# A change to a kernel

A Trainium2 kernel in raw Bass. Each change is traced through the code before it is run; then its result is given, and at the end why.

## The inputs

From the reference program:

~~~python
D_MODEL = 2048
BATCH = 1
SEQ = 256
DEPTH = 2
D_MIX = D_MODEL
EPS = 1e-6
SWA_HEAD_DIM = 64
SWA_HEADS = D_MIX // 2 // SWA_HEAD_DIM
SWA_KV_HEADS = 4
SWA_GROUP = SWA_HEADS // SWA_KV_HEADS
SWA_WIDTH = SWA_HEADS * SWA_HEAD_DIM
SWA_KV_WIDTH = SWA_KV_HEADS * SWA_HEAD_DIM
WINDOW = 128
ROT_DIM = SWA_HEAD_DIM // 4
ROPE_THETA = 500000.0
SG_WIDTH = D_MIX // 4
SG_GROUPS = 8
SG_GROUP_DIM = SG_WIDTH // SG_GROUPS
SG_CHUNK = 128
GLA_HEADS = 4
GLA_WIDTH = D_MIX // 4
GLA_DV = GLA_WIDTH // GLA_HEADS
GLA_DK = GLA_DV // 2
GLA_KEY_WIDTH = GLA_HEADS * GLA_DK
GLA_GATE_RANK = 16
GLA_GATE_TAU = 16.0
GLA_CHUNK = 64
IN_SIZES = (SWA_WIDTH, SWA_KV_WIDTH, SWA_KV_WIDTH,
            SG_WIDTH, SG_WIDTH,
            GLA_KEY_WIDTH, GLA_KEY_WIDTH, GLA_WIDTH,
            GLA_GATE_RANK,
            D_MIX)
IN_PROJ_WIDTH = SWA_WIDTH + 2 * SWA_KV_WIDTH + 2 * SG_WIDTH + 2 * GLA_KEY_WIDTH + GLA_WIDTH + GLA_GATE_RANK + D_MIX
CHUNK = 64
Q_BLOCK = 128
HA = 8
HB = 4
def setup_inputs(seed=0):
    out = dict(first_inputs(seed))
    for name, value in second_inputs(seed + 1).items():
        if name != "x":
            out[name + "_2"] = value
    return out
def setup_inputs(seed=0):
    import zlib
    import numpy as np
    out = dict(_drawn_inputs(seed))
    spreads = {}
    factors = {'swa_sinks': 7.861,
     'sg_ln_g': 6.328,
     'sg_ln_b': 8.0,
     'gla_b_gate': 3.141,
     'gla_norm_g': 2.973,
     'attn_norm_2': 3.655,
     'q_a_norm_2': 8.0,
     'kv_a_norm_2': 8.0,
     'lambda_q1_2': 7.929,
     'lambda_q2_2': 3.064,
     'lambda_k2_2': 3.648,
     'diff_subln_2': 5.616,
     'rel_bias_2': 7.268,
     'final_norm_2': 2.797}
    for name, (base, spread) in spreads.items():
        noise = np.random.default_rng([zlib.crc32(name.encode()), seed]).standard_normal(out[name].shape)
        drawn = base * np.exp(spread * noise) if base else spread * noise
        out[name] = __import__('jax').numpy.asarray(drawn.astype(out[name].dtype))
    for name, factor in factors.items():
        out[name] = (out[name] * factor).astype(out[name].dtype)
    return out
~~~

## The kernel

This version passes the check below. Parts that the changes do not touch are left out, as marked.

~~~python
from contextlib import ExitStack
import math
import numpy as np
import concourse.bass as bass
from concourse import mybir
F32 = mybir.dt.float32
F32R = mybir.dt.float32r
I32 = mybir.dt.int32
ACT = mybir.ActivationFunctionType
ALU = mybir.AluOpType
AX = mybir.AxisListType
P = 128
TOK = 2
# ... lines 14 to 18 left out
RAW_SLOTS = 10
SPLIT_SLOTS = 4
AHEAD = 2
TAIL = 4
GROUP = 1024
COLS = 512
LINE = 512
HD = 64
QH, KVH = 16, 4
C_Q, C_K, C_V, C_SU, C_SV, C_CQ, C_CK, C_CV, C_CG, C_Z = 0, 1024, 1280, 1536, 2048, 2560, 2816, 3072, 3584, 3600
# ... lines 29 to 33 left out
C_CQ2, C_CKV, C_KR, C_QB, C_KB, C_VB, C_QC, C_KC, C_VC = 0, 384, 512, 576, 1088, 1600, 2112, 2624, 3136
W2 = 3648
HA, NOPE, ROPE, VA = 8, 128, 64, 128
# ... lines 37 to 89 left out
    def __call__(self, sem, by=1):
# ... lines 91 to 96 left out
def weight_products():
# ... lines 98 to 104 left out
    yield "z1", "w_in", 1, 0, KC, C_Z, D, COLS
    yield "out1", "w_out", 1, 0, KC, 0, D, COLS
    tile = W2 // 8
# ... lines 108 to 115 stand in the diff
        for h in range(2):
            yield f"up{l}{h}", "w_up_2", l, 0, KC, h * UPC, UPC, 2 * P
            yield f"down{l}{h}", "w_down_2", l, h * UPC // P, UPC // P, 0, D, COLS
def per_group(width):
    return max(1, GROUP // width)
def group_major(w, k0, chunks, col0, ncols, width):
# ... lines 122 to 127 stand in the diff
        self.name, self.w, self.chunks, self.width, self.lhs = name, w, chunks, width, lhs
        self.kind = name.rstrip("01")
        self.layer = int(name[len(self.kind)])
        self.tiles = ncols // width
        self.col0, self.lhs0, self.evac, self.swept, self.pinned = col0, lhs0, evac, swept, pinned
# ... lines 133 to 135 left out
        self.groups = [(k, min(per, chunks - k)) for k in range(0, chunks, per)]
    def steps(self):
        tiles, groups = range(self.tiles), range(len(self.groups))
# ... lines 139 to 144 left out
def build(nc, io):
    ctx = ExitStack()
    with ctx:
        cursor = [(nc.sbuf_base + 63) // 64 * 64]
        made = {}
        def at(name, shape, dt, offset):
            made[name] = nc.alloc_sbuf_tensor_at(name, shape, dt, offset=offset)
            return made[name]
        def words(shape):
            return int(np.prod(shape[1:]))
        def sb(name, shape, dt=F32):
# ... lines 156 to 158 left out
        class Area:
            def __init__(self, start):
                self.start = self.end = start
            def __call__(self, name, shape, dt=F32):
                t = at(name, shape, dt, self.end)
                self.end += (4 * words(shape) + 31) // 32 * 32
                return t
# ... lines 166 to 173 left out
        stat = sb("stat", [P, 64])
# ... lines 175 to 187 left out
        w_lo = at("w_lo", [P, RAW_SLOTS, GROUP], F32R, cursor[0] - 4 * RAW_SLOTS * GROUP)
        def blocks(ring, slot, cnt, width):
            return ring[:, slot, 0:cnt * width].rearrange("p (c n) -> p c n", n=width)
        w_hi = sb("w_hi", [P, SPLIT_SLOTS, GROUP], F32R)
        def hi_blocks(slot, cnt, width):
            pitch = (width + 3) // 4 * 4
            return blocks(w_hi, slot, cnt, pitch)[:, :, 0:width]
        hf = sb("hf", [P, 2, 2, 2 * P])
        work_at = cursor[0]
        A1 = Area(work_at)
# ... lines 198 to 216 left out
        A1k = Area(A1.end)
# ... lines 218 to 229 left out
        out_sb = proj
        oc = gle[:, :, :, :].rearrange("p a b n -> p (a b n)")
# ... lines 232 to 241 stand in the diff
        k_rope = at("k_rope", [P, TOK, 2, ROPE], F32, A2.end - 4 * 2 * COLS)
        bias_d = A2("bias_d", [P, 4, 2 * P])
# ... lines 244 to 258 stand in the diff
        dtmp = A2v("dtmp", [P, 2, P])
        A2m = Area(work_at)
# ... lines 261 to 264 left out
        A3 = Area(hT_at)
        frow = A3("frow", [P, D])
# ... lines 267 to 273 stand in the diff
            return ctx.enter_context(nc.semaphore(name))
        raw_landed = [sem(f"raw_landed{i}") for i in range(RAW_SLOTS)]
        class S:
# ... lines 277 to 284 left out
            hi_ready = sem("hi_ready")
            group_read = sem("group_read")
            group_multiplied = sem("group_multiplied")
            act_evacuated = sem("act_evacuated")
# ... lines 289 to 293 left out
            act_step = sem("act_step")
            dve_step = sem("dve_step")
            pool_step = sem("pool_step")
            lhs_hi = sem("lhs_hi")
            lhs_ready = sem("lhs_ready")
            squares_ready = sem("squares_ready")
            var_ready = sem("var_ready")
            rstd_ready = sem("rstd_ready")
# ... lines 302 to 324 left out
            final_ready = sem("final_ready")
            mla_done = sem("mla_done")
# ... lines 327 to 332 stand in the diff
            late_ready = sem("late_ready")
            v_ready = sem("v_ready")
# ... lines 335 to 340 left out
        jobs = {}
# ... lines 342 to 344 left out
        group_at = []
# ... lines 346 to 382 left out
        hT = (hT_hi, hT_lo)
# ... lines 384 to 391 left out
        def product(name, lhs, **how):
            _, _, _, chunks, col0, ncols, width = shapes[name]
            return Job(name, io[f"w_{name}"], chunks, ncols, width, lhs, col0=col0, **how)
# ... lines 395 to 398 left out
        parts += [(product("in1", hT, swept=True), [0] + pace(22, 16)),
                  (product("rest1", hT), pace(16, 48)),
                  (product("z1", hT), pace(16, 32)),
                  (product("out1", hT, evac="dve", tail=TAIL), ())]
        cT = (cT_hi, cT_lo)
# ... lines 404 to 410 stand in the diff
                    product(f"down{l}{h}", (uT_hi, uT_lo), evac="dve", tail=TAIL if l == DEPTH - 1 and h else 0))])]
        plan(*parts, mods=mods)
# ... lines 413 to 418 left out
        def lead(name, *steps, first=0, at=lead_at):
            for b, L in enumerate(steps):
                at.setdefault(L, []).append((jobs[name], first + b))
        def after(name, *steps):
            return [jobs[name].L + k for k in steps]
# ... lines 424 to 426 left out
        lead("in1", *after("in1", 0, 5, 8, 11, 14, 17, 20), first=1)
        lead("c20", *after("c20", 0, 1, 2, 3, 4, 5, 6), first=1)
        for q, name in enumerate(("inb0", "inc0", "ind0")):
# ... lines 430 to 436 stand in the diff
            lead(f"up{l}0", *after(f"up{l}0", -4, -3, -2, -1, 0, 1, 3, 4))
        lead("c21", *after("c21", -8, -7, -6, -5, -4, -3, 3, 4))
        led = {job.name for at in (lead_first, lead_at) for steps in at.values() for job, _ in steps}
        y_at = {L: (l, k) for l in range(DEPTH) for k, L in enumerate(after(f"out{l}", -9, -5, 1))}
        ups = [jobs[f"up{l}{h}"] for l in range(DEPTH) for h in range(2)]
# ... lines 442 to 445 left out
        def ahead(jobs_):
            groups = list(each_group(jobs_))
            upto = 0
            for q, group in enumerate(groups):
                end = min(q + AHEAD + 1, len(groups))
                yield (*group, [(job, j, L) for job, i, j, L in groups[upto:end]])
                upto = end
        def take(steps, k):
            for _ in range(k):
                next(steps)
        def finish(steps):
            for _ in steps:
                pass
        def shares(weights):
            return [sum(weights[:k + 1]) / sum(weights) for k in range(len(weights))]
        class Walk:
            def __init__(self, *steps):
                self.steps, self.at = steps, 0
            def upto(self, L):
                while self.at < L:
# ... lines 466 to 471 stand in the diff
                    self.upto(first + int((last - first) * share))
                    next(mixer)
                finish(mixer)
        def pinned(job, i):
            return job.pinned and i == job.turns
        def bank(job, i, t):
            if job.swept and i == 2 or pinned(job, i):
                return 4 + t
            return 2 * ((job.T + i) % 2) + t
# ... lines 481 to 493 left out
            def slots(self, l):
                return (len(self.prep) + 1) // 2 + len(self.groups) + self.lags[l]
        def repeat(ap, times):
            return ap.unsqueeze(1).broadcast_to([ap.shape[0], times, ap.shape[-1]])
        def spread(ap, times):
            return ap.unsqueeze(2).broadcast_to([ap.shape[0], ap.shape[-1], times])
        def flat(ap):
            return ap.rearrange("p h n -> p (h n)")
        def head_pairs(src, col, stride, width, heads, dst):
            return [([(0, P, flat(dst[:, h:h + 2]))],
                     [src[:, t, col + (h + a) * stride:col + (h + a) * stride + width]
                      for a in range(2) for t in range(TOK)]) for h in range(0, heads, 2)]
# ... lines 506 to 518 left out
        swa.prep = head_pairs(proj, C_Q, P, P, QH // 2, q1T)
# ... lines 520 to 523 left out
        mla = Mixer(HA, VA, (NOPE + ROPE) ** -0.5, (probs2[:, 0], probs2[:, 1]), probs2T, padded=lambda l: (S.rope_padded, 2 * (l + 1)))
        mla.q = lambda h: qaT[:, h]
        mla.k = lambda h: kaT[:, h]
        def mla_scores(t, hs):
            n = slice(t * P, (t + 1) * P)
            out = []
            for j in range(0, len(hs), 2):
                out.append((j, 2, qrT[:, hs[j] // 2, n], krT[:, :, 0:(t + 1) * P], True, False))
                out += [(j + a, 1, qaT[:, hs[j + a], n], kaT[:, hs[j + a], 0:(t + 1) * P].unsqueeze(1), False, a == 1)
# ... lines 533 to 546 stand in the diff
        dif.q = lambda u: qaT[:, u // 2]
        dif.k = lambda u: kaT2[:, u // 2]
        dif.scores = lambda t, hs: paired(dif, t, hs)
        dif.v = lambda u, kk: proj2[:, kk, C_VB + (u // 2) * P:C_VB + (u // 2 + 1) * P]
        dif.prep = head_pairs(proj2, C_QB, P, P, 4, qaT)
        dif.prep += [(halves(kaT2, h), [proj2[:, t, C_KB + (h + a) * P:C_KB + (h + a + 1) * P]
                                        for a in range(2) for t in range(TOK)]) for h in range(0, 4, 2)]
        dif.masks = lambda t, hs: [(j, j + 2, repeat(bias_d[:, hs[j] // 2, (1 - t) * P:], 2)) for j in range(0, len(hs), 2)]
        dif.out = lambda t, u: proj2[:, t, C_QB + (u // 2) * P:C_QB + (u // 2 + 1) * P]
        chk = Mixer(4, P, P ** -0.5, (probs2[:, 0], probs2[:, 1]), probs2T)
        chk.q = lambda h: qaT[:, h]
        chk.k = lambda h: kaT[:, h]
        chk.scores = lambda t, hs: own(chk, t, hs)
        chk.v = lambda h, kk: proj2[:, kk, C_VC + h * P:C_VC + (h + 1) * P]
        chk.prep = head_pairs(proj2, C_QC, P, P, 4, qaT) + head_pairs(proj2, C_KC, P, P, 4, kaT)
        chk.masks = lambda t, hs: [(0, len(hs), bias_c[:, hs[0]:hs[0] + len(hs), (1 - t) * P:])]
        chk.out = lambda t, hs: proj2[:, t, C_QC + hs[0] * P:C_QC + (hs[-1] + 1) * P].rearrange("p (h d) -> p h d", d=P)
# ... lines 564 to 584 left out
        def rows_value(block, l, part=None):
            if block == 1:
                return 16 * ROWS1 * (l + 1)
# ... lines 588 to 599 stand in the diff
            if half == 1:
                eng.wait_ge(S.dve_evacuated, jobs[f"oc{l}"].E + 4)
            elif l:
                eng.wait_ge(S.dve_evacuated, jobs[f"down{l - 1}1"].E + 4)
# ... lines 604 to 606 left out
        def _(sp):
# ... lines 608 to 611 left out
            for G, (src, size) in enumerate(loads):
                slot = G % RAW_SLOTS
                if G >= RAW_SLOTS:
                    before = G - RAW_SLOTS
                    if before in multiplied_of:
                        sp.wait_ge(S.group_multiplied, multiplied_of[before])
                    else:
                        sp.wait_ge(S.group_read, before + 1)
# ... lines 620 to 692 left out
        def _(act):
            n = Tally()
            def link(ins):
                ins.then_inc(S.act_step, 1)
                act.wait_ge(S.act_step, n(S.act_step))
            def hi(job, j, L):
                G = group_at[L]
                act.wait_ge(raw_landed[G % RAW_SLOTS], 16 * (G // RAW_SLOTS + 1))
                if L >= SPLIT_SLOTS:
                    act.wait_ge(S.group_multiplied, L - SPLIT_SLOTS + 1)
                c, w = job.groups[j][1], job.width
                act.activation(hi_blocks(L % SPLIT_SLOTS, c, w), blocks(raw, G % RAW_SLOTS, c, w), ACT.Copy
                               ).then_inc(S.hi_ready, 1)
            def evacuate(job, i):
                act.wait_ge(S.group_multiplied, tile_multiplied(job, i))
                kind, l = job.kind, job.layer
                if kind == "ina":
# ... lines 710 to 712 left out
                    a.then_inc(S.act_evacuated, 1)
                    return
                if kind in ("in", "rest"):
                    c0, c1 = job.col0 + i * job.width, job.col0 + (i + 1) * job.width
# ... lines 717 to 719 left out
                    for k, (t, a, b, g) in enumerate(pieces):
                        ins = act.activation(proj[:, t, a:b], ps[:, bank(job, i, t), a - c0:b - c0],
                                             ACT.Gelu_apprx_tanh if g else ACT.Copy)
                        if k < len(pieces) - 1:
# ... lines 724 to 741 stand in the diff
                        dst, scale = proj2[:, t, c:c + job.width], stat[:, 8 + t:9 + t]
                    a = act.activation(dst, src, f, scale=scale)
                    a.then_inc(S.act_evacuated if t else S.act_step, 1)
                n(S.act_step)
            def split_bank(dst, b, scale=None, bias=None, layer=None):
# ... lines 747 to 750 left out
                if u >= 2:
                    act.wait_ge(S.lhs_ready, u - 1)
                src = ps[:, 6 + (n.so_far(S.act_bank_filled) - 1) % 2]
                if scale is None:
                    act.activation(hf[:, u % 2].rearrange("p c n -> p (c n)"), src, ACT.Copy).then_inc(S.act_bank_drained, 1)
# ... lines 756 to 765 left out
                act.activation(dst[:, 2 * b:2 * b + 2], hf[:, u % 2], ACT.Copy).then_inc(S.lhs_hi, 1)
# ... lines 767 to 785 left out
            def tail(job, t):
                if job.kind == "out":
                    if t == 0:
                        act.wait_ge(S.out_scaled, job.layer + 1)
                    else:
                        if job.layer == 0:
                            x_squares(0)
                        act.wait_ge(S.group_multiplied, job.L + job.tiles * len(job.groups))
# ... lines 794 to 810 left out
            def split(job, b):
                l = job.layer
                if job.kind in ("ina", "inb", "inc", "ind", "in"):
# ... lines 814 to 820 stand in the diff
                else:
                    split_bank(hT_hi, b)
            def wide():
                prev = None
                for job, i, j, L, splits in ahead(order):
# ... lines 826 to 841 left out
                    last = len(job.groups) - 1
# ... lines 843 to 885 left out
            def gla(l):
# ... lines 887 to 895 left out
                for lev in range(1, LEVELS + 2):
# ... lines 897 to 899 left out
                    act.activation(f(glf[:, lev % 2]), f(gle[:, lev % 2]), ACT.Exp, scale=-1.0 / 16).then_inc(S.gla_factor, 1)
# ... lines 901 to 903 left out
            def mixers1(l):
                if l == 0:
                    d = jobs["ind0"]
                    act.wait_ge(S.group_multiplied, d.L + d.tiles * len(d.groups))
# ... lines 908 to 915 left out
                if l == 0:
                    act.wait_ge(S.dve_evacuated, d.E + 6)
# ... lines 918 to 923 left out
                yield from gla(l)
            def mla_steps(l):
# ... lines 926 to 931 stand in the diff
                yield
                yield
            def chk_steps(l):
                yield
                yield from attention(chk, l)
# ... lines 937 to 942 left out
            walk = Walk(wide())
            for l in range(DEPTH):
                walk.upto(jobs["in1"].L if l else 0)
                if l == 0:
                    for i in range(D // COLS):
                        square_sums(i, x, probs[:, 0, 0:COLS])
                    act.wait_ge(S.rstd_ready, 1)
# ... lines 950 to 956 left out
                first, last, slots = mix1(l)
# ... lines 958 to 960 left out
            for l in range(DEPTH):
                c2, oc_, up = (jobs[name] for name in (f"c2{l}", f"oc{l}", f"up{l}0"))
# ... lines 963 to 972 left out
                act.wait_ge(S.act_evacuated, c2.E + 2)
                for j, (t, c0, c1) in enumerate(((0, C_CQ2, C_CKV), (1, C_CQ2, C_CKV), (0, C_CKV, C_KR), (1, C_CKV, C_KR))):
# ... lines 975 to 986 stand in the diff
            walk.upto(state["L"])
            act.wait_ge(S.columns_ready, TOK)
            act.wait_ge(S.rstd_ready, rstd_value(DEPTH, 1))
            act.activation(fx[:, 1, 0:FINAL], fx[:, 1, 0:FINAL], ACT.Copy, scale=stat[:, 9:10]).then_inc(S.late_ready, 1)
# ... lines 991 to 993 left out
        def _(dve):
            n = Tally()
            def link(ins):
                ins.then_inc(S.dve_step, 1)
                dve.wait_ge(S.dve_step, n(S.dve_step))
            def lo(job, j, L):
                dve.wait_ge(S.hi_ready, L + 1)
                c, w, s = job.groups[j][1], job.width, L % SPLIT_SLOTS
                r = group_at[L] % RAW_SLOTS
                dve.tensor_tensor(blocks(w_lo, r, c, w), blocks(raw, r, c, w), hi_blocks(s, c, w).bitcast(F32),
                                  ALU.subtract).then_inc(S.group_read, 1)
# ... lines 1005 to 1199 left out
            def rstd():
                dve.wait_ge(S.rstd_ready, n.so_far(S.var_ready))
            def rotate(heads_at, cos, sin, half, tmp, out_at=None):
                t1, t2 = heads_at(0, half), heads_at(half, 2 * half)
                a, b, c, d = tmp
                dve.tensor_tensor(a, t1, cos, ALU.mult)
                dve.tensor_tensor(b, t2, sin, ALU.mult)
                dve.tensor_tensor(c, t2, cos, ALU.mult)
                link(dve.tensor_tensor(d, t1, sin, ALU.mult))
                out_at = out_at or heads_at
                dve.tensor_tensor(out_at(0, half), a, b, ALU.subtract)
                return dve.tensor_tensor(out_at(half, 2 * half), c, d, ALU.add)
# ... lines 1212 to 1368 left out
            def gla(l):
# ... lines 1370 to 1399 left out
                for t in range(TOK):
                    b = dve_bank()
                    drained(dve.tensor_copy(oc[:, t * COLS:(t + 1) * COLS], ps[:, b]))
# ... lines 1403 to 1422 left out
                yield from gla(l)
            def mla_steps(l):
# ... lines 1425 to 1436 stand in the diff
                    link(rotate(lambda a, b: kr[:, a:b], cos, sin, 32, [v[:, 0:32] for v in tmp]))
# ... lines 1438 to 1443 stand in the diff
            def dif_steps(l, lam_init):
                yield from attention(dif, l)
                yd = [proj2[:, t, C_QB:C_QB + 4 * P].rearrange("p (h d) -> p h d", h=4) for t in range(TOK)]
                for t in range(TOK):
                    sq = probs2[:, t].rearrange("p (h d) -> p h d", h=4)
                    link(dve.tensor_tensor(sq, yd[t], yd[t], ALU.mult))
                    link(dve.tensor_reduce(stat[:, 4 * t:4 * t + 4], sq, AX.X, ALU.add))
                variance([(0, 8, P)])
                yield
                rstd()
                dve.wait_ge(S.rows_landed, rows_value(2, l))
                for t in range(TOK):
                    link(dve.tensor_tensor(yd[t], yd[t], spread(stat[:, 8 + 4 * t:12 + 4 * t], P), ALU.mult))
                    dve.scalar_tensor_tensor(out=yd[t], in0=yd[t], scalar=1.0 - lam_init, in1=repeat(subln[:], 4),
                                             op0=ALU.mult, op1=ALU.mult).then_inc(S.yd_ready, 1)
                yield
            def chk_steps(l):
                dve.wait_ge(S.rows_landed, rows_value(2, l))
                link(dve.tensor_tensor(bias_c[:], bias_c[:], repeat(K["chunk"], 4), ALU.add))
                yield
                yield from attention(chk, l)
# ... lines 1465 to 1498 left out
            for l in range(DEPTH):
# ... lines 1500 to 1520 left out
                dve.wait_ge(S.group_read, mod_at[l, 3 * KC - 1, 1] + 1)
# ... lines 1522 to 1525 left out
                for i in range(D // COLS):
# ... lines 1527 to 1530 left out
                    drained(dve.tensor_copy(gp[i], ps[:, b]))
# ... lines 1532 to 1536 left out
            for l in range(DEPTH):
                lam_init = 0.8 - 0.6 * math.exp(-0.3 * l)
                c2, up = jobs[f"c2{l}"], jobs[f"up{l}0"]
                walk.upto(c2.L + (2 if l else 11))
                x_variance()
# ... lines 1542 to 1557 stand in the diff
                rstd()
                dve.tensor_tensor(stat[:, 56:58], stat[:, 8:10], stat[:, 8:10], ALU.mult).then_inc(S.rstd_squared, 1)
            walk.upto(state["L"])
        @block.tensor
        def _(pe):
# ... lines 1563 to 1575 left out
            def transposes(sources, rows=P):
                b = act_bank()
                for j, s in enumerate(sources):
                    mm = pe.transpose(ps[0:rows, b, j * P:(j + 1) * P], s, ident)
                mm.then_inc(S.act_bank_filled, 1)
            def multiply(job, i, j, L, led_to):
# ... lines 1582 to 1584 left out
                elif j == 0 and T >= 2 and not pinned(job, i):
# ... lines 1586 to 1588 left out
                    pe.wait_ge(S.act_evacuated if before.evac == "act" else S.dve_evacuated,
                               before.E + T - 2 - before.T + 1)
                if job.kind == "up":
                    turned_product(job, i, j, L, led_to).then_inc(S.group_multiplied, 1)
# ... lines 1593 to 1598 stand in the diff
                mm = group_product(job, i, j, L, (0,), led_to)
                if j == len(job.groups) - 1:
                    mm.then_inc(S.first_token, 1)
                    for back in reversed(range(job.tail)):
                        group_product(job, i, j - back, L - back, (1,)).then_inc(S.group_multiplied, 1)
            def group_product(job, i, j, L, tokens, led_to=None):
                hi, lo = job.lhs
                k0, cnt = job.groups[j]
# ... lines 1607 to 1609 left out
                terms = [(c, t, ps[:, bank(job, i, t), 0:job.width]) for c in range(cnt) for t in tokens]
                wh = hi_blocks(L % SPLIT_SLOTS, cnt, job.width)
                wl = blocks(w_lo, group_at[L] % RAW_SLOTS, cnt, job.width)
                def rows(v, c, t):
                    return v[:, job.lhs0 + k0 + c, t * P:(t + 1) * P]
                pe.wait_ge(S.hi_ready, L + 1)
                if led_to:
                    pe.wait_ge(S.lhs_hi, led_to[0])
                for c, t, o in terms:
                    pe.matmul(o, rows(hi, c, t), wh[:, c], start=start and c == 0, stop=False)
                pe.wait_ge(S.group_read, group_at[L] + 1)
                for c, t, o in terms:
                    pe.matmul(o, rows(hi, c, t), wl[:, c], start=False, stop=False)
                if led_to:
                    pe.wait_ge(S.lhs_ready, led_to[1])
                for c, t, o in terms:
                    mm = pe.matmul(o, rows(lo, c, t), wh[:, c], start=False, stop=stop and c == cnt - 1)
                return mm
            def turned_product(job, i, j, L, led_to):
                k0, cnt = job.groups[j]
                start, stop = k0 == 0, k0 + cnt == job.chunks
                terms = [(c, f, ps[:, bank(job, i, f)]) for c in range(cnt) for f in range(2)]
                wh = hi_blocks(L % SPLIT_SLOTS, cnt, job.width)
                wl = blocks(w_lo, group_at[L] % RAW_SLOTS, cnt, job.width)
                pe.wait_ge(S.hi_ready, L + 1)
                if led_to:
                    pe.wait_ge(S.lhs_ready, led_to[1])
                for c, f, o in terms:
                    pe.matmul(o, wh[:, c, f * P:(f + 1) * P], hT_both[:, k0 + c].rearrange("p a n -> p (a n)"),
                              start=start and c == 0, stop=False)
                pe.wait_ge(S.group_read, group_at[L] + 1)
                for c, f, o in terms:
# ... lines 1642 to 1652 stand in the diff
                if job.kind == "oa":
                    return y_mla[:, t, n_]
                if job.kind == "ob":
# ... lines 1656 to 1662 left out
            def busy_until(job):
                if job.name == "ina0":
                    pe.wait_ge(S.group_read, len(mods_first) - 2)
# ... lines 1666 to 1673 left out
            def turn(job, b):
# ... lines 1675 to 1678 left out
                    pe.wait_ge(S.xn_ready, 4 * l + b // 2 + 1)
                elif kind == "c2" and l == 0:
                    pe.wait_ge(S.x_ready, 4 * (DEPTH - 1) + b // 2 + 1)
# ... lines 1682 to 1689 stand in the diff
                    pe.wait_ge(S.yd_ready, TOK * (l + 1))
                elif kind == "oc":
                    dve_done()
# ... lines 1693 to 1705 left out
            def products():
                for job, i, j, L in each_group(order):
                    leads = 2 if job.kind == "up" else 1
                    led_to = (n(S.lhs_hi, leads), n(S.lhs_ready, leads)) if job.name in led and i == 0 else None
                    multiply(job, i, j, L, led_to)
                    yield
            fill, product = fills(), products()
            walk = Walk(fill, product)
            def spread(first, last, mixer, slots):
                walk.upto(first)
                for share in shares(slots):
                    more = first + int((last - first) * share) - walk.at
                    take(fill, more)
# ... lines 1719 to 1724 stand in the diff
                    if m is mla and i == m.roped:
                        pe.wait_ge(S.rotated, n(S.rotated))
                    transposes(sources)
# ... lines 1728 to 1730 left out
                for s in range(len(m.groups) + m.lags[l]):
                    if s < len(m.groups):
# ... lines 1733 to 1740 left out
                        for j, w, q, k, first, last in m.scores(t, hs):
                            mm = pe.matmul(o[:, j:j + w], q, k, start=first, stop=last)
                        mm.then_inc(S.dve_bank_filled, 1)
# ... lines 1744 to 1775 left out
            def gla(l):
# ... lines 1777 to 1823 left out
                for t in range(TOK):
                    b = dve_bank()
                    terms = [(0, 0)] if t == 0 else [(1, 1), (2, 0)]
                    for h in range(GH):
                        for a, (i, sv) in enumerate(terms):
                            mm = pe.matmul(ps[:, b, h * P:(h + 1) * P], pairs[:, i, h * P:(h + 1) * P],
                                           proj[:, sv, C_CV + h * P:C_CV + (h + 1) * P],
                                           start=a == 0, stop=a == len(terms) - 1)
                    mm.then_inc(S.dve_bank_filled, 1)
                yield
                yield
            def mixers1(l):
# ... lines 1836 to 1842 left out
                yield from attention(swa, l)
                yield from spatial(l)
# ... lines 1845 to 1851 stand in the diff
                yield from attention(dif, l)
                yield
                yield
            def chk_steps(l):
                pe.wait_ge(S.act_evacuated, jobs[f"rest2{l}"].E + 5)
                yield
                yield from attention(chk, l)
            pe.wait_ge(S.const_landed, 48)
            for l in range(DEPTH):
                spread(*mix1(l)[:2], mixers1(l), mix1(l)[2])
                walk.upto(jobs[f"out{l}"].L + 3)
                for i in range(D // COLS):
                    take(fill, 1)
                    pe.wait_ge(S.diag_ready, n(S.diag_ready))
                    b = dve_bank()
                    pe.matmul(ps[:, b], K["ones"], diag[i % 2], start=True, stop=True).then_inc(S.dve_bank_filled, 1)
# ... lines 1868 to 1876 stand in the diff
    return v.reshape(v.shape[0], -1, P).transpose(2, 0, 1)
def kernel(**inputs):
# ... lines 1879 to 1884 stand in the diff
    for name, source, l, k0, chunks, col0, ncols, width in weight_products():
        arrays[f"w_{name}"] = group_major(a[source][l], k0, chunks, col0, ncols, width)
# ... lines 1887 to 1904 left out
~~~

## The check

Each version is built for the chip and then run in the instruction-level simulator with its race detector on. The run must end, and the outputs must be finite and agree with the reference within bounds. A version can fail by a data race, a semaphore race, a deadlock, NaN or inf, wrong values, a read of memory that it has not written, or a refusal by the build. The simulator fills memory that was never written with NaN and refuses most reads of bytes that still belong to an earlier tile.

## Change 1, to the kernel above

~~~diff
--- before.py
+++ after.py
@@ -108,8 +108,10 @@
     for l in range(DEPTH):
         yield f"c2{l}", "w_in_2", l, 0, KC, 0, 2 * tile, tile
         yield f"in2{l}", "w_in_2", l, 0, KC, 2 * tile, tile, tile
-        yield f"uq{l}", "w_uq_2", l, 0, 3, 0, HA * (NOPE + ROPE), COLS
-        yield f"ukv{l}", "w_ukv_2", l, 0, 1, 0, HA * (NOPE + VA), COLS
+        yield f"uqn{l}", "w_uq_2", l, 0, 3, 0, HA * NOPE, COLS
+        yield f"uqr{l}", "w_uq_2", l, 0, 3, HA * NOPE, HA * ROPE, COLS
+        yield f"ukn{l}", "w_ukv_2", l, 0, 1, 0, HA * NOPE, COLS
+        yield f"uv{l}", "w_ukv_2", l, 0, 1, HA * NOPE, HA * VA, COLS
         yield f"rest2{l}", "w_in_2", l, 0, KC, 3 * tile, 5 * tile, tile
         for name, k0, cnt in (("oa", 0, 8), ("ob", 8, 4), ("oc", 12, 4)):
             yield f"{name}{l}", "w_o_2", l, k0, cnt, 0, D, COLS
@@ -122,6 +124,9 @@
     per, tiles = per_group(width), ncols // width
     v = w[k0 * P:(k0 + chunks) * P, col0:col0 + ncols].reshape(chunks, P, tiles, width)
     return np.concatenate([v[k:k + per].transpose(2, 1, 0, 3).reshape(tiles, -1) for k in range(0, chunks, per)], axis=1)
+def heads_apart(w, first):
+    v = w.reshape(*w.shape[:2], HA, -1)
+    return np.concatenate([part.reshape(*w.shape[:2], -1) for part in (v[..., :first], v[..., first:])], axis=2)
 class Job:
     def __init__(self, name, w, chunks, ncols, width, lhs, col0=0, lhs0=0, evac="act", swept=False,
                  pinned=False, tail=0, paired=False):
@@ -232,10 +237,10 @@
         osq = glf[:, :, :, :].rearrange("p a b n -> p (a b n)")
         A2 = Area(work_at)
         proj2 = A2("proj2", [P, TOK, W2])
-        qm = A2("qm", [P, TOK, HA * (NOPE + ROPE)])
-        y_mla = qm[:, :, 0:HA * VA]
+        y_mla = A2("y_mla", [P, TOK, HA * VA])
+        qr = y_mla[:, :, 0:HA * ROPE]
         kv_at = A2.end
-        kv = A2("kv", [P, TOK, HA * (NOPE + VA)])
+        kv = A2("kv", [P, TOK, HA * VA])
         probs2 = A2("probs2", [P, 2, COLS])
         q_rope = at("q_rope", [P, TOK, HA, ROPE], F32, A2.end - 4 * 2 * COLS)
         probs2T = A2("probs2T", [P, 2, COLS])
@@ -244,15 +249,13 @@
         qrT = A2("qrT", [P, HA // 2, 2 * P])
         krT = A2("krT", [P, 2, 2 * P])
         kaT2 = at("kaT2", [P, 4, 2, 2 * P], F32, A2.end)
-        A2k = Area(A2.end)
         kaT = A2("kaT", [P, HA, 2 * P])
-        rt = A2k("rt", [P, 2, COLS])
-        lam4 = A2k("lam4", [P, 4, HD])
-        lamt = A2k("lamt", [P, 2, HD])
-        A2q = Area(A2.end)
-        cT_hi = A2q("cT_hi", [P, 4, 2 * P], F32R)
-        cT_lo = A2q("cT_lo", [P, 4, 2 * P], F32R)
+        rt = at("rt", [P, 2, COLS], F32, A2.end)
+        cT_hi = A2("cT_hi", [P, 4, 2 * P], F32R)
+        cT_lo = A2("cT_lo", [P, 4, 2 * P], F32R)
         qaT = A2("qaT", [P, HA, 2 * P])
+        lam4 = A2("lam4", [P, 4, HD])
+        lamt = A2("lamt", [P, 2, HD])
         A2v = Area(kv_at)
         bias_c = A2v("bias_c", [P, 4, 2 * P])
         subln = A2v("subln", [P, P])
@@ -267,7 +270,7 @@
         fx = A3("fx", [P, TOK, D])
         assert A3.end <= hT_at + 2 * 4 * KC * 2 * P
         for area, end in ((A1, nc.sbuf_usable_end), (A2, nc.sbuf_usable_end), (A2m, nc.sbuf_usable_end),
-                          (A1k, A1.end), (A2v, kv_at + 4 * 2 * HA * (NOPE + VA))):
+                          (A1k, A1.end), (A2v, kv_at + 4 * 2 * HA * VA)):
             assert area.end <= end, (area.start, area.end, end)
         ps = ctx.enter_context(nc.psum_tensor("ps", [P, 8, COLS], F32))
         def sem(name):
@@ -327,6 +330,7 @@
             yd_ready = sem("yd_ready")
             gelu_ready = sem("gelu_ready")
             c_ready = sem("c_ready")
+            c_scaled = sem("c_scaled")
             out_squared = sem("out_squared")
             out_scaled = sem("out_scaled")
             columns_ready = sem("columns_ready")
@@ -404,7 +408,8 @@
         for l in range(DEPTH):
             parts += [(job, ()) for job in (
                 product(f"c2{l}", hT), product(f"in2{l}", hT),
-                product(f"uq{l}", cT), product(f"ukv{l}", cT, lhs0=3), product(f"rest2{l}", hT),
+                product(f"uqn{l}", cT), product(f"uqr{l}", cT), product(f"ukn{l}", cT, lhs0=3),
+                product(f"uv{l}", cT, lhs0=3), product(f"rest2{l}", hT),
                 *[product(f"{name}{l}", hT, lhs0=k0, evac="dve") for name, k0 in (("oa", 0), ("ob", 8), ("oc", 12))],
                 *[job for h in range(2) for job in (
                     product(f"up{l}{h}", hT, evac="dve", paired=h == 0),
@@ -430,7 +435,7 @@
             lead(name, *after(name, -2, -1), first=2 * q + 2)
         for l in range(DEPTH):
             lead(f"out{l}", *after(f"out{l}", -5, -4, -3, -2, -1, 0, 3, 4))
-            lead(f"uq{l}", *after(f"uq{l}", -3, -2))
+            lead(f"uqn{l}", *after(f"uqn{l}", -3, -2))
             lead(f"oa{l}", *after(f"oa{l}", -4, -3, -2, -1))
             lead(f"ob{l}", *after(f"ob{l}", -4, -3), first=4)
             lead(f"oc{l}", *after(f"oc{l}", -2, -1), first=6)
@@ -466,6 +471,11 @@
                     for s_ in self.steps:
                         next(s_)
                     self.at += 1
+            def follow(self, places, mixer):
+                for q in places:
+                    self.upto(q + 1)
+                    next(mixer)
+                finish(mixer)
             def spread(self, first, last, mixer, slots):
                 self.upto(first)
                 for share in shares(slots):
@@ -533,14 +543,12 @@
                         for a in range(2)]
             return out
         mla.scores = mla_scores
-        mla.v = lambda h, kk: kv[:, kk, h * 256 + NOPE:(h + 1) * 256]
-        mla.prep = (head_pairs(qm, 0, 192, NOPE, HA, qaT)
-                    + head_pairs(kv, 0, 256, NOPE, HA, kaT)
-                    + [([(0, P, flat(qrT[:, h:h + 2]))], [q_rope[:, t, 2 * (h + a):2 * (h + a) + 2].rearrange("p h d -> p (h d)")
+        mla.v = lambda h, kk: kv[:, kk, h * VA:(h + 1) * VA]
+        mla.prep = ([([(0, P, flat(qrT[:, h:h + 2]))], [q_rope[:, t, 2 * (h + a):2 * (h + a) + 2].rearrange("p h d -> p (h d)")
                                                           for a in range(2) for t in range(TOK)]) for h in range(0, HA // 2, 2)]
                     + [([(0, ROPE, krT[0:ROPE, 0]), (ROPE, P, krT[ROPE:P, 1])],
                         [k_rope[:, t].rearrange("p h d -> p (h d)") for t in range(TOK)])])
-        mla.roped = HA
+        mla.roped = 0
         mla.masks = lambda t, hs: [(0, len(hs), repeat(K["chunk"][:, (1 - t) * P:], len(hs)))]
         mla.out = lambda t, hs: y_mla[:, t, hs[0] * VA:(hs[-1] + 1) * VA].rearrange("p (h d) -> p h d", d=VA)
         dif = Mixer(8, P, HD ** -0.5, (probs2[:, 0], probs2[:, 1]), probs2T, padded=lambda l: (S.dif_padded, 2 * (l + 1)))
@@ -588,12 +596,11 @@
             return 16 * (ROWS1 * DEPTH + ROWS2 * l + (2 if part == "first" else ROWS2))
         def mix1(l):
             return jobs["z0" if l == 0 else "rest1"].L + 2, jobs[f"z{l}"].L + 31, mix1_slots(l)
-        def mix_mla(l):
-            return jobs[f"rest2{l}"].L + 2, jobs[f"rest2{l}"].L + 28, [1] * (1 + mla.slots(l))
-        def mix_dif(l):
-            return jobs[f"rest2{l}"].L + 28, jobs[f"oa{l}"].L + 8, [1] * (dif.slots(l) + 2)
-        def mix_chk(l):
-            return jobs[f"oa{l}"].L + 8, jobs[f"ob{l}"].L + 5, [1] * (1 + chk.slots(l))
+        MLA_AT = [1, 2, 6, 7, 8, 10, 12, 14, 16, 18, 20, 22]
+        DIF_AT = [24, 25, 26, 28, 30, 32, 34, 36, 38, 40, 41, 42]
+        CHK_AT = [43, 44, 45, 46, 48, 50, 52, 54]
+        def places(l, at):
+            return [jobs[f"rest2{l}"].L + q for q in at]
         def rstd_value(l, k):
             return 11 + 4 * l + k + 1
         def x_complete(eng, l, half):
@@ -724,18 +731,21 @@
                             link(ins)
                     ins.then_inc(S.act_evacuated, 1)
                     return
+                if kind in ("uqn", "ukn"):
+                    b, dst = bank(job, i, 0), (qaT if kind == "uqn" else kaT)[:, 4 * i:4 * i + 4]
+                    act.activation(dst.rearrange("p h n -> p (h n)"), ps[:, b:b + 2].rearrange("p b n -> p (b n)"), ACT.Copy
+                                   ).then_inc(S.act_evacuated, 1)
+                    return
                 for t in range(TOK):
                     src = ps[:, bank(job, i, t), 0:job.width]
                     c = job.col0 + i * job.width
                     f, scale = ACT.Copy, 1.0
                     if kind == "z":
                         dst, f = proj[:, t, c:c + job.width], ACT.Silu
-                    elif kind == "uq":
-                        if i == 0 and t == 0:
-                            act.wait_ge(S.rstd_ready, rstd_value(l, 1))
-                        dst, scale = qm[:, t, c:c + job.width], stat[:, 12 + t:13 + t]
-                    elif kind == "ukv":
-                        dst, scale = kv[:, t, c:c + job.width], stat[:, 14 + t:15 + t]
+                    elif kind == "uqr":
+                        dst = qr[:, t]
+                    elif kind == "uv":
+                        dst = kv[:, t, i * COLS:(i + 1) * COLS]
                     else:
                         if kind == "c2" and i == 0:
                             act.wait_ge(S.rstd_ready, rstd_value(l, 0))
@@ -814,7 +824,7 @@
                     split_bank(hT_hi, b, hcol, mod[:, l], l)
                 elif job.kind == "c2":
                     split_bank(hT_hi, b, cols2[:, l, 0:KC])
-                elif job.kind == "uq":
+                elif job.kind == "uqn":
                     split_bank(cT_hi, b, cols2[:, l, 32:36])
                 elif job.kind == "up":
                     split_bank(hT_hi, b, cols2[:, l, KC:2 * KC])
@@ -926,6 +936,7 @@
                 act.wait_ge(S.lam_in, l + 1)
                 act.activation(stat[:, 48:50], stat[:, 48:50], ACT.Exp).then_inc(S.lam_exp, 1)
                 yield
+                yield
                 yield from attention(mla, l)
             def dif_steps(l):
                 yield from attention(dif, l)
@@ -975,12 +986,9 @@
                     act.activation(kv[:, 0, 0:c1 - c0], proj2[:, t, c0:c1], ACT.Square, accum_out=stat[:, 4 + j:5 + j]
                                    ).then_inc(S.squares_ready, 1)
                     act.wait_ge(S.squares_ready, n(S.squares_ready))
-                first, last, slots = mix_mla(l)
-                walk.spread(first, last, mla_steps(l), slots)
-                first, last, slots = mix_dif(l)
-                walk.spread(first, last, dif_steps(l), slots)
-                first, last, slots = mix_chk(l)
-                walk.spread(first, last, chk_steps(l), slots)
+                walk.follow(places(l, MLA_AT), mla_steps(l))
+                walk.follow(places(l, DIF_AT), dif_steps(l))
+                walk.follow(places(l, CHK_AT), chk_steps(l))
                 for i in range(D // COLS):
                     walk.upto(up.L + 2 + i)
                     squares_of(oc_, i, kv[:, 1, 0:COLS])
@@ -1425,12 +1433,12 @@
                 dve.wait_ge(S.rows_landed, rows_value(2, l, "first"))
                 link(dve.tensor_tensor(lamt[:], lam4[:, 0:2], lam4[:, 2:4], ALU.mult))
                 dve.tensor_reduce(stat[:, 48:50], lamt[:], AX.X, ALU.add).then_inc(S.lam_in, 1)
-                dve.wait_ge(S.act_evacuated, jobs[f"ukv{l}"].E + 4)
+                dve.wait_ge(S.act_evacuated, jobs[f"uv{l}"].E + 2)
                 tmp = [rt[:, i // 2, (i % 2) * 2 * P:(i % 2 + 1) * 2 * P] for i in range(4)]
                 for t in range(TOK):
-                    q = qm[:, t].rearrange("p (h d) -> p h d", h=HA)
+                    q = qr[:, t].rearrange("p (h d) -> p h d", h=HA)
                     cos, sin = K["cos2"][:, 32 * t:32 * t + 32], K["sin2"][:, 32 * t:32 * t + 32]
-                    link(rotate(lambda a, b: q[:, :, NOPE + a:NOPE + b], repeat(cos, HA), repeat(sin, HA), 32,
+                    link(rotate(lambda a, b: q[:, :, a:b], repeat(cos, HA), repeat(sin, HA), 32,
                                 [v.rearrange("p (h n) -> p h n", h=HA) for v in tmp],
                                 lambda a, b: q_rope[:, t, :, a:b]))
                     kr = proj2[:, t, C_KR:C_KR + ROPE]
@@ -1438,6 +1446,7 @@
                     a = dve.tensor_copy(k_rope[:, t], repeat(kr, 2))
                     if t == 0:
                         link(a)
+                        yield
                 a.then_inc(S.rotated, 1)
                 yield
                 yield from attention(mla, l)
@@ -1542,16 +1551,18 @@
                 walk.upto(c2.L + 18)
                 dve.wait_ge(S.squares_ready, n(S.squares_ready, 4))
                 variance([(4, 6, C_CKV), (6, 8, C_KR - C_CKV)])
-                first, last, slots = mix_mla(l)
-                walk.spread(first, last, mla_steps(l), slots)
+                walk.upto(c2.L + 19)
+                rstd()
+                for j, (t, c0, c1) in enumerate(((0, C_CQ2, C_CKV), (1, C_CQ2, C_CKV), (0, C_CKV, C_KR), (1, C_CKV, C_KR))):
+                    c = proj2[:, t, c0:c1]
+                    dve.tensor_scalar(c, c, stat[:, 12 + j:13 + j], None, ALU.mult).then_inc(S.c_scaled, 1)
+                walk.follow(places(l, MLA_AT), mla_steps(l))
                 dve.wait_ge(S.lam_exp, l + 1)
                 a = dve.tensor_scalar(stat[:, 52:53], stat[:, 48:49], stat[:, 49:50], lam_init, ALU.subtract, ALU.add)
                 a.then_inc(S.mla_done, 1)
                 dve.wait_ge(S.mla_done, l + 1)
-                first, last, slots = mix_dif(l)
-                walk.spread(first, last, dif_steps(l, lam_init), slots)
-                first, last, slots = mix_chk(l)
-                walk.spread(first, last, chk_steps(l), slots)
+                walk.follow(places(l, DIF_AT), dif_steps(l, lam_init))
+                walk.follow(places(l, CHK_AT), chk_steps(l))
                 walk.upto(up.L + 6)
                 x_variance()
                 walk.upto(up.L + 12)
@@ -1593,6 +1604,9 @@
                     return
                 if job.kind == "down" and i == 0:
                     pe.wait_ge(S.u_split, up_tiles(ups[2 * job.layer + int(job.name[-1])], j))
+                if job.kind in ("uqn", "ukn"):
+                    heads_product(job, i, j, L, led_to).then_inc(S.group_multiplied, 1)
+                    return
                 if not job.in_tail(i, j):
                     group_product(job, i, j, L, range(TOK), led_to).then_inc(S.group_multiplied, 1)
                     return
@@ -1642,11 +1656,34 @@
                     mm = pe.matmul(o[:, 0:2 * P], wl[:, c, f * P:(f + 1) * P], hT_hi[:, k0 + c],
                                    start=False, stop=stop and c == cnt - 1)
                 return mm
+            def heads_product(job, i, j, L, led_to):
+                k0, cnt = job.groups[j]
+                start, stop = k0 == 0, k0 + cnt == job.chunks
+                terms = [(c, h, ps[:, bank(job, i, h // 2), h % 2 * 2 * P:(h % 2 + 1) * 2 * P])
+                         for c in range(cnt) for h in range(4)]
+                wh = hi_blocks(L % SPLIT_SLOTS, cnt, job.width)
+                wl = blocks(w_lo, group_at[L] % RAW_SLOTS, cnt, job.width)
+                at0 = job.lhs0 + k0
+                pe.wait_ge(S.hi_ready, L + 1)
+                if led_to:
+                    pe.wait_ge(S.lhs_hi, led_to[0])
+                for c, h, o in terms:
+                    pe.matmul(o, wh[:, c, h * P:(h + 1) * P], cT_hi[:, at0 + c],
+                              start=start and c == 0 and h % 2 == 0, stop=False)
+                pe.wait_ge(S.group_read, group_at[L] + 1)
+                for c, h, o in terms:
+                    pe.matmul(o, wl[:, c, h * P:(h + 1) * P], cT_hi[:, at0 + c], start=False, stop=False)
+                if led_to:
+                    pe.wait_ge(S.lhs_ready, led_to[1])
+                for c, h, o in terms:
+                    mm = pe.matmul(o, wh[:, c, h * P:(h + 1) * P], cT_lo[:, at0 + c], start=False,
+                                   stop=stop and c == cnt - 1 and h % 2 == 1)
+                return mm
             def lead_chunk(job, c, t):
                 n_ = slice(c * P, (c + 1) * P)
                 if job.kind in ("c2", "up"):
                     return x[:, t, n_]
-                if job.kind == "uq":
+                if job.kind == "uqn":
                     return proj2[:, t, n_]
                 if job.kind == "out":
                     return proj[:, t, C_Z + c * P:C_Z + (c + 1) * P]
@@ -1682,8 +1719,8 @@
                 elif kind in ("c2", "up"):
                     last = jobs[f"down{l - 1}1" if kind == "c2" else f"oc{l}"]
                     pe.wait_ge(S.dve_evacuated, last.E + b // 2 + 1)
-                elif kind == "uq":
-                    pe.wait_ge(S.act_evacuated, jobs[f"c2{l}"].E + 2)
+                elif kind == "uqn":
+                    pe.wait_ge(S.c_scaled, 4 * (l + 1))
                 elif kind == "oa":
                     pe.wait_ge(S.mla_done, l + 1)
                 elif kind == "ob":
@@ -1719,6 +1756,14 @@
                     next(mixer)
                     take(product, more)
                     walk.at += more
+                finish(mixer)
+            def place(at, mixer):
+                walk.upto(at[0])
+                for q, after_ in zip(at, at[1:] + [at[-1] + 1]):
+                    take(fill, after_ - q)
+                    next(mixer)
+                    take(product, after_ - q)
+                    walk.at += after_ - q
                 finish(mixer)
             def attention(m, l):
                 for i, (_, sources) in enumerate(m.prep):
@@ -1845,7 +1890,8 @@
                 yield from gla(l)
             def mla_steps(l):
                 yield
-                pe.wait_ge(S.act_evacuated, jobs[f"ukv{l}"].E + 4)
+                yield
+                pe.wait_ge(S.act_evacuated, jobs[f"uv{l}"].E + 2)
                 yield from attention(mla, l)
             def dif_steps(l):
                 pe.wait_ge(S.act_evacuated, jobs[f"rest2{l}"].E + 2)
@@ -1868,9 +1914,9 @@
                     take(product, 1)
                     walk.at += 1
             for l in range(DEPTH):
-                spread(*mix_mla(l)[:2], mla_steps(l), mix_mla(l)[2])
-                spread(*mix_dif(l)[:2], dif_steps(l), mix_dif(l)[2])
-                spread(*mix_chk(l)[:2], chk_steps(l), mix_chk(l)[2])
+                place(places(l, MLA_AT), mla_steps(l))
+                place(places(l, DIF_AT), dif_steps(l))
+                place(places(l, CHK_AT), chk_steps(l))
             walk.upto(state["L"])
 _INPUTS = ("x", "swa_sinks", "sg_ln_g", "sg_ln_b", "gla_w_gate_up", "gla_norm_g", "diff_subln_2", "final_norm_2")
 def columns(v):
@@ -1879,6 +1925,7 @@
     import concourse.bacc as bacc
     from concourse.bass_utils import run_bass_kernel_spmd as run
     a = {k: np.asarray(v) for k, v in inputs.items()}
+    a["w_uq_2"], a["w_ukv_2"] = (heads_apart(a[k], NOPE) for k in ("w_uq_2", "w_ukv_2"))
     const, levels, diff = constants()
     arrays = {k: a[k] for k in _INPUTS}
     arrays["c"] = a["c"]
~~~

### Trace

1. Hunks in order.
- Products: `uq`/`ukv` become `uqn`, `uqr`, `ukn`, `uv`. `heads_apart` permutes weight columns.
- SBUF: `qm` becomes `y_mla` with `qr` inside it. `kv` halves. `rt` goes onto `cT_hi`, and `lam4`/`lamt` go after `qaT`. The `A2v` bound shrinks.
- Semaphore: `c_scaled` is added.
- Plan, lead and split: renamed to `uqn`.
- Walks: `follow` and `place` replace `spread`, with fixed lists.
- MLA prep loses the `qaT`/`kaT` transposes, and `roped` becomes 0.
- ACT evacuates `uqn`/`ukn` straight to `qaT`/`kaT`.
- DVE scales the c columns, and rotation reads `qr` with a yield between tokens.
- PE: `heads_product` is added and waits move to `uv` and `c_scaled`.

2. Weight order. `w_uq_2` columns are 8 heads of 192. After `heads_apart` they are 8x128 nope, then 8x64 rope. `uqn` takes 0..1024 and `uqr` 1024..1536. `w_ukv_2` gives 8x128 keys and 8x128 values. `mla.v` reads `h * VA`. Tile i of `uv` lands at `i * COLS`, so head 4 is at column 512. The indices agree.

3. Step and tile counts. `per_group(512)` is 2. `uqn` has 2 tiles x 2 groups = 4 steps, `uqr` 2, `ukn` 2, `uv` 2: ten steps and seven tiles. Before, `uq` had 3x2 and `ukv` 4x1, also ten and seven. `name.rstrip("01")` gives the right kinds. The lead supplies two splits, and tile 0 of `uqn` has groups j = 0, 1, so `led_to` counts two. The second split fills chunks 2 and 3, so `ukn` with `lhs0=3` reads a finished chunk.

4. Does `heads_product` damage a neighbour in PSUM? Heads 0 and 1 share bank b at columns 0..255 and 256..511; heads 2 and 3 share b+1. In the first pass c=0, h=0 has `start` and clears the bank's bits. Head 1 has no start, finds clear bits and overwrites. Head 2 clears only b+1. For c=1 and for group 2 all starts are false, so they add. The Trainium skill's PSUM page allows exactly this, `first_mm` only on the first matmul in the bank with disjoint columns. The three terms are hi·hi, lo·hi and hi·lo. Each output is 256 columns in one bank, the stationary slice is 128 columns, and both operands are F32R.

5. Evacuation. `ps[:, b:b + 2]` is 1024 fp32 per partition and `qaT[:, 4*i:4*i+4]` is 4x256 = 1024. The order is head then token, as `qaT[:, h, n]` needs. It follows `group_multiplied` for the tile and increments `act_evacuated` once, as every other kind does. `act_step` is neither incremented nor counted on this path, since the return precedes `n(S.act_step)`. That closes the count.

6. Normalisation. The scale was applied at evacuation, from stat 12..15. It is now applied on the c columns: j=0,1 use `stat[:, 12..13]` on 0..384, j=2,3 use 14..15 on 384..512. A row scale commutes with the product, and `cols2` is per column. Can DVE overwrite what ACT's Square still reads? It waits for all four `squares_ready` first, then for `rstd()`. PE waits for `c_scaled >= 4*(l+1)`; four increments per layer give 4 and 8. `C_KR` columns stay unscaled, as before.

7. Does the new DVE wait at c2.L+19 close a cycle? c2 has 16 steps, in2 8, so `uqn.L` is c2.L+24 and its leads are at +21 and +22. DVE has run its steps through +18 when it stops. The four variances were signalled at +18 without needing any later low. The line that produces `rstd_ready` is left out. No printed dependency makes it need lows beyond +18.

8. Aliases. `rt` is 2x512 words, exactly `cT_hi`'s 4x256. Rotation waits `uv.E + 2`, both `uv` tiles, so every product reading cT has finished. `lam4` must leave `kaT`, now written early by `ukn`; it sits after `qaT`. `qr` lies inside `y_mla`; outputs are written only after scores, which follow `rotated`. `A2v` needs 1024 words for `bias_c`, 128 for `subln`, 256 for `dtmp`: 1408 within 2048.

9. Scratch `kv[:, 1, 0:COLS]` now begins 4096 bytes into kv and lies over `subln` and `dtmp`. `subln` is last read before `yd_ready`, which precedes ob and thus oc's squares. The area overlaid on `work_at` for the MLP also moves relative to kv, `bias_d` and `krT`. Those declarations and the row-load and pad waits are left out. DVE consumes the squares by up.L+6, before most later up tiles, but the full map cannot be formed.

10. Yields. MLA has 2 extra yields on each engine: PE two bare, ACT after lam_exp plus one, DVE after token 0 and after `rotated`. Prep is 3 entries, so 2 slots. With groups of 4 heads at one key block and 2 at two, there are 2+4 = 6 groups; with lag 2 the total is 12, matching `MLA_AT`. DIF: 2+6+2+2 = 12. CHK: 1+2+3+2 = 8. The lag itself is left out, but all three lists agree with 2.

11. Do the walks block each other? At q=1 DVE has run its steps through rest2.L+1, sends `lam_in`, then waits for `uv`. ACT waits `lam_in`, which DVE issues before its own wait. PE performs products through +5 before its first attention wait at q=6; DVE reaches +3 at q=2 and +7 at q=6, with nothing in between waiting on PE's mixer. ACT at q=6 splits up to about +8, needing multiplied count +5, which PE has passed. Middle, q=24: PE has products through 23; ACT's hi of 26 needs product 22. Last CHK place 54: products through 53 are issued, the same margin. Formerly PE's mixer slot ran even further behind ACT's target, so the margin widens.

12. Rotation race. Token 0's `rotate` links its products and its result before token 1 reuses `rt`; the copy is linked too. `roped = 0` makes PE wait for `rotated` before the first transpose, covering q_rope and k_rope.

13. Weighing. No printed line yields a failure. The riskiest new access is the direct write of `kaT`/`qaT` with `rt` over `cT_hi`, closed by `jobs[f"uv{l}"].E + 2`. Residual doubt lies in unseen waits for buffers whose offsets moved. The forecast is a pass.

Verdict before the run: it passes the check (chance of passing: 75 in 100).

### Result

The version failed with a data race.

~~~text
RaceCondition: Single-core race (core 0)
WRITE(stat_55) without proper synchronization with prior op READ(stat_55) which is Activation instruction #775, but this WRITE is only synchronized with Activation instructions through #774.
Prior Instruction I-4521 : ACT Activation wait:S[group_multiplied]>=338 out=[dt.float32@proj2_93_set+3192:[[7296, 128], [1, 456]]] in=[dt.float32@ps_set+1024:[[4096, 128], [1, 456]], 0, dt.float32@stat_55_set+8:[[64, 128], [1, 1]], 0] func=ActivationFunctionType.Copy  update:S[act_step]++1
Current Instruction I-2553 :  PL TensorTensor wait:S[var_ready]>=14 out=[dt.float32@stat_55_set+8:[[64, 128], [1, 8]]] in=[dt.float32@stat_55_set:[[64, 128], [1, 8]], dt.float32@minus_half_54_set:[[8, 128], [1, 8]]] op=AluOpType.pow  update:S[rstd_ready]++1
~~~

## Trying a fix

The prior READ is I-4521, Activation #775: an evacuation to `proj2` + 3192 = 7 * 456, so `rest2` tile 4, token 0 in layer 0, scaled by `stat[:, 8:9]`. The current WRITE is I-2553, the Pool `pow` over `stat[:, 8:16]` after `var_ready` 14, from `variance([(0, 8, P)])` in `dif_steps`. `rest2` has 5 tiles of 8 groups; tile 4 ends at step +39. The old span put this variance near `rest2.L` + 46; `DIF_AT` puts its eleventh slot at 41. Its chain knows ACT only through #774. No printed DVE wait orders it after that evacuation, so the schedule lists set it off. A repair needs all five `rest2` evacuations before the variance signal. `rest2.E + 5` counts token 1 of tile 4, issued after #775. Waiting there keeps the schedule. The later x variances follow the same wait on DVE.

~~~diff
--- before.py
+++ after.py
@@ -1458,4 +1458,5 @@
                     link(dve.tensor_tensor(sq, yd[t], yd[t], ALU.mult))
                     link(dve.tensor_reduce(stat[:, 4 * t:4 * t + 4], sq, AX.X, ALU.add))
+                dve.wait_ge(S.act_evacuated, jobs[f"rest2{l}"].E + 5)
                 variance([(0, 8, P)])
                 yield
~~~

The DVE wait precedes its `var_ready` signal, so the Pool write inherits the order after both tokens of `rest2` tile 4, in both layers. At slot 41 DVE has run its steps through +41, while the last product is +39, so ACT should reach the evacuation without later DVE work. This matches the two-step margin of the existing `uv` wait. The risks are a left-out evacuation lag and a later race over moved buffers that this one hid. A pass is more likely. Chance of passing: 74 in 100.

The patched version gave wrong values.

~~~text
output 0 (1, 256, 2048): relative error 1.241e+00 (under 2e-2 is asked for); farthest at (0, 199, 1318): 6.760412693023682 for -11.441298484802246
~~~

### A second try, on top of the first

The race of the first try is gone, and the wrong values that it hid now show. At a slot q, `follow` on ACT and DVE handles the steps through q before `next(mixer)`. `place` on PE takes the fills of every step up to the next slot first. `DIF_AT` holds 36, 38 and 40, and `oa` leads lie at +36 to +39: PE fills leads 37 and 39 before the mixer transposes of slots 36 and 38, while ACT reaches them afterwards. `ob`'s lead at +53 meets `CHK_AT` 52 likewise. Act banks go by the running count of `act_bank_filled`, so ACT likely splits a mixer bank as a lead and the reverse, with every count met and no race. `spread` used one boundary for both engines. PE has to fill only step q before that slot.

~~~diff
--- before.py
+++ after.py
@@ -1760,10 +1760,10 @@
                 finish(mixer)
             def place(at, mixer):
-                walk.upto(at[0])
-                for q, after_ in zip(at, at[1:] + [at[-1] + 1]):
-                    take(fill, after_ - q)
+                for q in at:
+                    walk.upto(q)
+                    take(fill, 1)
                     next(mixer)
-                    take(product, after_ - q)
-                    walk.at += after_ - q
+                    take(product, 1)
+                    walk.at += 1
                 finish(mixer)
             def attention(m, l):
~~~

Now PE fills through q, runs the mixer slot and only then fills q + 1, as `follow` does, so leads 37, 39 and 53 meet ACT in its own order. Step and yield totals do not change, and products through q - 1 still precede the slot, enough for ACT's heads through q + 2. The risks are a left-out place where a lead stands elsewhere within a step, or a moved buffer that also spoils values. A pass is likelier than not. Chance of passing: 80 in 100.

The patched version passed the check.

The values now agree, so with the wait already in place, the new fill order in `place` removed the second fault; the wait alone had removed the race. Both are cures, though nothing was run on a chip. Which mixer slots call `transposes`, and where ACT's walk takes a lead within a step, stand in left-out lines, so the exchange of banks is inferred, as the second try's "likely" admits. PE gives up filling leads ahead of a slot, and DVE may wait for ACT; the fixed lists stay.

## Why change 1 failed

The message's rule is that a write must be ordered after another engine's last read; the Trainium skill's architecture page agrees that engines run independently and synchronize only through semaphores. Before the change, the later step's `hi_ready` chain from in-order ACT likely covered the read.

The second rule is that where banks are chosen by a running count, both engines must count their uses in one order; the shared `spread` boundaries kept it. On a chip, a late evacuation would scale its tile by the wrong statistic.

The trace in hindsight. Step 10 counted the resumes, "DIF: 2+6+2+2 = 12", but never mapped them to `DIF_AT`. Step 11 tested the new lists only for blocking. It assumed that order once supplied by distance between steps survived, and it did not compare the order in which `place` and `follow` take leads and mixer slots.

Printed lines were enough to raise the doubt: `take(fill, after_ - q)` stands before `next(mixer)` in `place`, `self.upto(q + 1)` before it in `follow`, and the `oa` and `ob` leads fall inside the lists. `split_bank` picks its source by `n.so_far(S.act_bank_filled)`, so a difference in order could be suspected.

Step 6 followed stat 12 to 15 for the moved c scaling but not stat 8 and 9, which the unchanged branch still reads for all five `rest2` tiles. Among its mixer steps PE waits for `E + 5` only in `chk_steps`, and no printed DVE wait did the same before the variance.

Step 13's "No printed line yields a failure" was therefore too strong.

To carry over. When a schedule change moves a mixer step earlier against the product steps, list the shared buffers it overwrites, statistic columns included. For each, find a wait, direct or through a chain of semaphores, that covers the last reader on another engine, because distance in steps may have been the only order. Where engines share banks by a running count, also write out each engine's order of leads and mixer slots and compare them.
